# A change to a kernel

A Trainium2 kernel in raw Bass. Each change is traced through the code before it is run; then its result is given, and at the end why.

## The inputs

From the reference program:

~~~python
D_MODEL = 2048
BATCH = 1
SEQ = 256
DEPTH = 1
ATTN_HEADS = 8
HEAD_DIM = 128
ATTN_WIDTH = ATTN_HEADS * HEAD_DIM
CONV_WIDTH = D_MODEL // 2
CONV_K = 3
MOBA_BLOCK = 256
MOBA_TOP_K = 3
QUERY_CHUNK = 64
D_FF = 4 * D_MODEL
PLE_DIM = 256
RMS_EPS = 1e-6
IN_SIZES = (ATTN_WIDTH, ATTN_WIDTH, ATTN_WIDTH, CONV_WIDTH, CONV_WIDTH, CONV_WIDTH, D_MODEL, D_MODEL)
IN_COLS = sum(IN_SIZES)
N_MIXERS = 2
N_META = 16
CONV_WIDTH_2 = 31
HEAD_DIM_2 = 64
N_HEADS = D_MODEL // HEAD_DIM_2
N_KV_HEADS = N_HEADS // 8
GROUP = N_HEADS // N_KV_HEADS
WINDOW = 128
BLOCK = 128
N_BUCKETS = 32
MAX_DISTANCE = 128
D_FF_2 = ((8 * D_MODEL + 3 * 256 - 1) // (3 * 256)) * 256
QKV_WIDTH = (N_HEADS + 2 * N_KV_HEADS) * HEAD_DIM_2
LN_EPS = 1e-5
NEG_INF = -1e30
_drawn_inputs = setup_inputs
def setup_inputs(seed=0):
    out = dict(first_inputs(seed))
    for name, value in second_inputs(seed + 1).items():
        if name != "x":
            out[name + "_2"] = value
    return out
def setup_inputs(seed=0):
    import zlib
    import numpy as np
    out = dict(_drawn_inputs(seed))
    spreads = {}
    factors = {'g_q': 8.0,
     'g_k': 8.0,
     'g_ple': 8.0,
     'conv_b_in_2': 4.461,
     'conv_b_dw_2': 2.784,
     'conv_ln_g_2': 4.317,
     'conv_ln_b_2': 4.998,
     'conv_b_out_2': 3.063,
     'norm_mix_pre_2': 4.579,
     'norm_mix_post_2': 5.173,
     'norm_ffn_pre_2': 4.368,
     'norm_ffn_post_2': 6.367}
    for name, (base, spread) in spreads.items():
        noise = np.random.default_rng([zlib.crc32(name.encode()), seed]).standard_normal(out[name].shape)
        drawn = base * np.exp(spread * noise) if base else spread * noise
        out[name] = jnp.asarray(drawn.astype(out[name].dtype))
    for name, factor in factors.items():
        out[name] = (out[name] * factor).astype(out[name].dtype)
    return out
~~~

## The kernel

This version passes the check below. Parts that the changes do not touch are left out, as marked.

~~~python
from contextlib import ExitStack
import concourse.bass as bass
from concourse import mybir
F32 = mybir.dt.float32
F32R = mybir.dt.float32r
ALU = mybir.AluOpType
ACT = mybir.ActivationFunctionType
AX_X = mybir.AxisListType.X
ds = bass.ds
P = 128
D = 2048
T = 256
KT = D // P
HEADS, HD = 8, 128
# ... lines 15 to 18 left out
META = 16
TM = T + META
TAPS2 = 31
# ... lines 22 to 40 left out
    at, hp, unit = {}, 0, 0
    for name, n, per in sizes:
# ... lines 43 to 46 left out
def two_block_kernel(nc, io, out):
    at, _, UNITS = plan()
    with ExitStack() as ctx:
        def sb(name, shape, dt=F32, where=ctx):
            return where.enter_context(nc.sbuf_tensor(name, shape, dt))
        def sem(name):
            return ctx.enter_context(nc.semaphore(name))
        r = sb("r", [P, KT, T])
        A = sb("A", [P, KT, 2 * TM], F32R)
        B = sb("B", [P, KT, 2 * T], F32R)
# ... lines 57 to 59 left out
        work = sb("work", [P, 12804])
# ... lines 61 to 67 left out
        ident = sb("ident", [P, P])
        ones_r = sb("ones_r", [P, P], F32R)
        three = sb("three", [P, 1])
        gv = sb("gv", [P, 2, P])
        taps2 = sb("taps2", [P, KT, TAPS2])
# ... lines 73 to 75 left out
            S = sb("S", [P, 3 * P], F32, early)
# ... lines 77 to 81 left out
        gp = ctx.enter_context(nc.psum_tensor("gp", [P, 4, 512], F32))
        xp = ctx.enter_context(nc.psum_tensor("xp", [P, 4, 512], F32))
        ones = ones_r[:].bitcast(F32)
        sq_parts = B[:, KT - 2:KT, :]
        def part(M, which, i, n):
            a = which * (TM if M is A else T)
            return M[:, i:i + n, a:a + T] if isinstance(i, int) else M[:, ds(i, n), a:a + T]
        def both_parts(M, kt):
            return M[:, kt, :].rearrange("p (a t) -> p a t", a=2)[:, :, 0:T]
        def area(a, n, w):
            return work[:, a:a + n * w].rearrange("p (n w) -> p n w", n=n)
        qkv = work[:, 0:24 * T].rearrange("p (a h t) -> p a h t", a=3, h=HEADS)
        qkv_flat = area(0, 24, T)
        GA = area(24 * T, KT, T)
        cr = area(40 * T, CT, T)
        cin = area(48 * T, 2, T + 2)
        GC = area(0, KT, T)
# ... lines 99 to 110 stand in the diff
        F = area(0, KT, T)
        ot = work[:, KT * T:3 * KT * T].rearrange("p (a d) -> p a d", a=2)
        vec = {}
        for row, name in enumerate(["g_mix", "g_mlp", "g_ple"]):
            vec[name] = (0, 16 * row)
        vec["b_in"], vec["b_dw"], vec["ln_g"], vec["ln_b"] = (0, 48), (0, 80), (0, 96), (0, 112)
        for row, name in enumerate(["b_out", "mix_pre", "mix_post", "ffn_pre", "ffn_post"]):
            vec[name] = (1, 16 * row)
        vec["g_q"], vec["g_k"], vec["w_conv"] = (1, 80), (1, 81), (1, 82)
        def col(name, i):
            half, c = vec[name]
            return gv[:, half, ds(c + i, 1)]
        loaded = [sem(f"loaded{i}") for i in range(RING)]
        hi_ready, lo_ready, unit_used = sem("hi_ready"), sem("lo_ready"), sem("unit_used")
        cross_out, evacuated = sem("cross_out"), sem("evacuated")
        x_loaded = [sem(f"x_loaded{i}") for i in range(4)]
        v_loaded, late_loaded, gain_loaded = sem("v_loaded"), sem("late_loaded"), sem("gain_loaded")
        consts, consts0 = sem("consts"), sem("consts0")
        x_turned, x_hi, h1_ready = sem("x_turned"), sem("x_hi"), sem("h1_ready")
        vec_turned, vec_ready = sem("vec_turned"), sem("vec_ready")
        acc_ready, squared = sem("acc_ready"), sem("squared")
        stat_ready, var_ready, root_ready = sem("stat_ready"), sem("var_ready"), sem("root_ready")
        inverse_ready = sem("inverse_ready")
        newton, rstd_ready = sem("newton"), sem("rstd_ready")
        r_updated, r_hi, r_ready = sem("r_updated"), sem("r_hi"), sem("r_ready")
        qk_sq, qk_sum, qk_var, qk_ln, qk_root = sem("qk_sq"), sem("qk_sum"), sem("qk_var"), sem("qk_ln"), sem("qk_root")
        qk_newton, qk_rstd, qk_hat, vh_ready = sem("qk_newton"), sem("qk_rstd"), sem("qk_hat"), sem("vh_ready")
        scored, masked, maxed, neg_max, expd = sem("scored"), sem("masked"), sem("maxed"), sem("neg_max"), sem("expd")
        inv_sum, probs, turned, pt_copied = sem("inv_sum"), sem("probs"), sem("turned"), sem("pt_copied")
        pv_done, attn_hi, attn_ready = sem("pv_done"), sem("attn_hi"), sem("attn_ready")
        qkv_ready, ga_ready, gc_ready = sem("qkv_ready"), sem("ga_ready"), sem("gc_ready")
        cc_normed, cin_ready, cr_step = sem("cc_normed"), sem("cin_ready"), sem("cr_step")
        cb_normed, cb_mul, cb_hi, conv1_ready = sem("cb_normed"), sem("cb_mul"), sem("cb_hi"), sem("conv1_ready")
        ga_sig, ga_y, gc_sig, gc_y = sem("ga_sig"), sem("ga_y"), sem("gc_sig"), sem("gc_y")
# ... lines 145 to 150 stand in the diff
        c2_normed, c2_sig, c2_ready, c2_pad = sem("c2_normed"), sem("c2_sig"), sem("c2_ready"), sem("c2_pad")
        tap_done, v_ready = sem("tap_done"), sem("v_ready")
        ln_sq, ln_summed = sem("ln_sq"), sem("ln_summed")
        mean_ready, centred, ln_normed, ln_silu, ln_hi, ln_ready = (sem("mean_ready"), sem("centred"), sem("ln_normed"),
                                                                    sem("ln_silu"), sem("ln_hi"), sem("ln_ready"))
        post_normed, post_sq, out_last = sem("post_normed"), sem("post_sq"), sem("out_last")
        glu_normed, glu_sig, glu_mul, glu_hi, glu_ready = (sem("glu_normed"), sem("glu_sig"), sem("glu_mul"),
                                                           sem("glu_hi"), sem("glu_ready"))
        out_ready, out_turned, stored = sem("out_ready"), sem("out_turned"), sem("stored")
        out_copied = [sem("out_copied0"), sem("out_copied1")]
        def tiles(w):
            return w.rearrange("o (k p) n -> p (o k) n", p=P)
        W = {n: tiles(io[n]) for n in ("w_in", "w_attn_out", "w_conv_out", "w_o", "w_up", "w_down", "w_ple_gate",
# ... lines 164 to 167 left out
        def _(sp):
# ... lines 169 to 176 left out
            def panels(phase, w, its, col0, first_it=0, row0=0):
                n0 = at[phase][1]
                with sp.Fori(first_it, its) as it:
                    for j in range(2):
                        panel(n0 + 8 * it + 4 * j, 0, w, row0, KT, col0 + (2 * it + j) * HPW)
            def pairs(phase, wa, ca, wb, cb, its):
                n0 = at[phase][1]
                with sp.Fori(0, its) as it:
                    panel(n0 + 8 * it, 0, wa, 0, KT, ca + it * HPW)
                    panel(n0 + 8 * it + 4, 0, wb, 0, KT, cb + it * HPW)
# ... lines 187 to 192 left out
            xv = io["x"].rearrange("b (a p) d -> p (b a) d", p=P)
# ... lines 194 to 205 left out
            sp.dma_start(p_raw, io["p"].rearrange("a b (k p) d -> p (a b k) d", p=P)).then_inc(late_loaded, 16)
            sp.wait_ge(vh_ready, HEADS)
            sp.dma_start(meta_raw, io["meta_tokens_2"]).then_inc(late_loaded, 16)
# ... lines 209 to 235 left out
        def _(pe):
            def step(hp, j, n0, M, kt0=0, units=4, slot0=0, ready=None, after=None, meta=False):
                for u in range(units):
# ... lines 239 to 244 left out
                    for k in range(4):
                        kt = kt0 + 4 * u + k
                        first, last = u == 0 and k == 0, u == units - 1 and k == 3
                        for m in range(2):
                            c = k * HPW + m * P
                            hi, lo = whi[:, slot, c:c + P], wlo[:, slot, c:c + P]
                            bank = gp[:, 2 * j + m, :]
                            if meta:
                                o = bank[:, 0:TM]
                                nc.tensor.matmul(o, hi, M[:, kt, 0:TM], start=first, stop=False)
                                nc.tensor.matmul(o, hi, M[:, kt, TM:2 * TM], start=False, stop=False)
                                done = nc.tensor.matmul(o, lo, M[:, kt, 0:TM], start=False, stop=last)
                            else:
                                nc.tensor.matmul(bank.rearrange("p (a t) -> p a t", a=2), hi, both_parts(M, kt),
                                                 start=first, stop=False)
                                done = nc.tensor.matmul(bank[:, T:2 * T], lo, M[:, kt, 0:T], start=False, stop=last)
                    done.then_inc(unit_used, 1)
# ... lines 262 to 264 left out
            def body(phase, it, M, ready, hooks=None, kt0=0, meta=False):
                hp0, n0 = at[phase]
                for j in range(2):
                    after = {u - 4 * j: f for u, f in (hooks or {}).items() if u // 4 == j}
                    step(hp0 + 2 * it + j, j, n0 + 8 * it + 4 * j, M, kt0, ready=ready, after=after, meta=meta)
            def column_sums(k):
                pe.wait_ge(acc_ready, 9 * (k + 1))
                nc.tensor.matmul(xp[:, 0, 0:T], ones, acc[:, 0:T], start=True, stop=False)
                nc.tensor.matmul(xp[:, 0, 0:T], ones, acc[:, T:2 * T], start=False, stop=True).then_inc(stat_ready, 1)
            pe.wait_ge(consts, 4)
            for c in range(4):
# ... lines 276 to 279 left out
                for kk in range(4):
                    for t in range(2):
                        kt = 4 * c + kk
                        o = (kk % 2) * T + t * P
                        done = nc.tensor.transpose(gp[:, 2 * j + kk // 2, o:o + P], xt[:, t, kt * P:kt * P + P], ident[:])
                done.then_inc(x_turned, 1)
# ... lines 286 to 299 stand in the diff
                def f():
                    pe.wait_ge(qk_sq, 3 * h + 3)
                    if past(h):
# ... lines 303 to 309 stand in the diff
                    if past(h):
# ... lines 311 to 345 stand in the diff
            for phase, kt0, ready in (("attn_out", 0, (attn_ready, HEADS, 0)), ("conv_out", CT, (conv1_ready, 0, 2))):
                hp0, n0 = at[phase]
                with pe.Fori(0, 2) as it:
                    for j in range(4):
                        step(hp0 + 4 * it + j, j % 2, n0 + 8 * it + 2 * j, B, kt0, 2, 2 * (j % 2), ready)
            pe.wait_ge(late_loaded, 32)
            for k in range(2):
                for t in range(2):
                    nc.tensor.transpose(xp[:, 1, k * T + t * P:k * T + t * P + P], p_raw[:, t, k * P:k * P + P], ident[:])
            for k in range(KT):
                done = nc.tensor.transpose(xp[:, 2, k * META:(k + 1) * META], meta_raw[:, k * P:k * P + P],
                                           ident[0:META, 0:META])
# ... lines 358 to 367 stand in the diff
                pe.wait_ge(lo_ready, n0 + u + 1)
                for j in range(2):
                    pe.wait_ge(evacuated, XSLOTS + hp0 + 2 * u + j - 1)
                    for k in range(2):
                        for m in range(2):
# ... lines 373 to 375 left out
                            done = nc.tensor.matmul(gp[:, 2 * j + m, T:2 * T], wlo[:, u, c:c + P], pT[:, k, 0:T],
                                                    start=False, stop=(k == 1))
                    done.then_inc([ple_half, unit_used][j], 1)
            column_sums(1)
            with pe.Fori(0, 4) as rnd:
                for phase, M, ready in (("up0", B, (r_ready, 0, 4)), ("down0", A, (hidden_ready, 8 * rnd, 2))):
# ... lines 382 to 389 left out
            def conv2(it, after=None):
                hp0, n0 = at["conv2"]
                for j in range(2):
                    step(hp0 + 2 * it + j, j, n0 + 8 * it + 4 * j, A, ready=(r_ready, 32, 4), meta=True,
# ... lines 394 to 398 left out
            for h in range(8):
                pe.wait_ge(v_ready, h + 1)
                for m in range(2):
                    done = nc.tensor.matmul(xp[:, 0, 0:T], ones, V[:, 2 * h + m, :], start=(h + m == 0), stop=(h + m == 8))
            done.then_inc(stat_ready, 1)
            for h in range(8):
                pe.wait_ge(ln_sq, h + 1)
                for m in range(2):
                    done = nc.tensor.matmul(xp[:, 1, 0:T], ones, [sq, acc][h % 2][:, m * T:m * T + T],
                                            start=(h + m == 0), stop=(h + m == 8))
                done.then_inc(ln_summed if h < 7 else stat_ready, 1)
# ... lines 410 to 412 left out
            body("glu0", 0, A, (r_ready, 48, 4), {6: [lambda: column_sums(5)]})
# ... lines 414 to 430 left out
            for c in range(4):
# ... lines 432 to 434 left out
                for t in range(2):
                    for kk in range(4):
                        bank = (gp if c < 2 else xp)[:, 2 * (c % 2) + t, kk * P:kk * P + P]
                        done = nc.tensor.transpose(bank, r[:, 4 * c + kk, t * P:t * P + P], ident[:])
                done.then_inc(out_turned, 1)
        @block.scalar
        def _(act):
            def take_hi(n, q, slot):
                act.wait_ge(loaded[slot], 16 * q + 16)
                if not isinstance(n, int) or n >= RING:
                    act.wait_ge(unit_used, n - RING + 1)
                nc.scalar.activation(whi[:, slot, :], stage[:, slot, :], ACT.Copy).then_inc(hi_ready, 1)
            def convert(n0, q0, units=4, slot0=0):
                for u in range(units):
                    if not isinstance(n0, int) or n0 + u + RING < UNITS:
                        take_hi(n0 + u + RING, q0 + 1 + (slot0 + u) // RING, (slot0 + u) % RING)
            def take_cross(hp, j, units_done, waited=None, bias=None):
                act.wait_ge(*(waited or (unit_used, units_done)))
                act.wait_ge(evacuated, XSLOTS + hp)
                if bias is None:
                    nc.scalar.activation(cross[:], gp[:, 2 * j:2 * j + 2, T:2 * T], ACT.Copy).then_inc(cross_out, 1)
# ... lines 456 to 459 left out
            def body(phase, it, tail, units=None):
                hp0, n0 = at[phase]
                for j in range(2):
                    n = n0 + 8 * it + 4 * j
                    for u in range(4):
                        take_hi(n + RING + u, n0 // RING + 2 * it + j + 1, u)
                        if units and 4 * j + u in units:
                            for f in units[4 * j + u]:
                                f()
                    take_cross(hp0 + 2 * it + j, j, n + 4)
                    tail(it, j)
            def none(it, j):
                pass
# ... lines 473 to 489 stand in the diff
            for c in range(4):
                act.wait_ge(x_turned, c + 1)
                j = c % 2
                nc.scalar.activation(r[:, 4 * c:4 * c + 4, :].rearrange("p (a b) t -> p a (b t)", a=2),
                                     gp[:, 2 * j:2 * j + 2, :], ACT.Copy).then_inc(evacuated, 1)
                act.wait_ge(evacuated, c + 1)
# ... lines 496 to 505 stand in the diff
                def roots():
                    act.wait_ge(qk_var, h + 1)
                    if past(h):
                        act.wait_ge(qk_hat, 2 * h)
# ... lines 510 to 564 stand in the diff
                hp0, n0 = at[phase]
                with act.Fori(0, 2) as it:
                    for j in range(4):
                        n = n0 + 8 * it + 2 * j
                        convert(n, n0 // RING + 2 * it, 2, 2 * j)
# ... lines 570 to 572 left out
            nc.scalar.activation(pT[:, :, 0:T], xp[:, 1, :].rearrange("p (k t) -> p k t", k=2), ACT.Copy).then_inc(late_hi, 1)
            nc.scalar.activation(metaT[:].rearrange("p k t -> p (k t)"), xp[:, 2, 0:KT * META], ACT.Copy).then_inc(late_hi, 1)
            def hi_of_r(c0, M, gain, hp):
                act.wait_ge(r_updated, c0 + hp + 1)
                for m in range(2):
                    nc.scalar.activation(part(M, 0, 2 * hp + m, 1), r[:, ds(2 * hp + m, 1), :], ACT.Copy,
# ... lines 579 to 591 left out
            def ffn1(rnd, last):
                hp0, n0 = at["up0"]
                with act.Fori(0, 4) as it:
                    for j in range(2):
# ... lines 596 to 599 left out
                        nc.scalar.activation(part(A, 0, 4 * it + 2 * j, 2), s[:, j, :, 0:T], ACT.Copy).then_inc(up_hi, 1)
# ... lines 601 to 611 left out
            def gate_tail(it, j):
                hp = 2 * it + j
                act.wait_ge(gate_normed, hp + 1)
                nc.scalar.activation(s[:, j, :, 0:T], s[:, j, :, 0:T], ACT.Sigmoid).then_inc(gate_sig, 1)
                hi_of_r(40, A, "mix_pre", hp)
            body("gate", 0, root_first(2, gate_tail))
            act.wait_ge(meta_step, 6)
            nc.scalar.activation(A[:, :, T:TM], metaT, ACT.Copy).then_inc(meta_hi, 1)
            with act.Fori(1, 4) as it:
                body("gate", it, gate_tail)
            def conv2(it, first=False):
                hp0, n0 = at["conv2"]
                for j in range(2):
# ... lines 625 to 630 left out
                    nc.scalar.activation(s[:, j, :, :], gp[:, 2 * j:2 * j + 2, 0:TM], ACT.Copy).then_inc(evacuated, 1)
# ... lines 632 to 634 left out
                for m in range(2):
                    nc.scalar.activation(s[:, 1, m, :], s[:, 1, m, :], ACT.Sigmoid,
                                         bias=col("b_in", KT + 2 * it + m)).then_inc(c2_sig, 1)
# ... lines 638 to 667 left out
            def glu(rnd, it, hp_done=0):
                def tail(it, j):
                    if j == 1:
# ... lines 671 to 674 left out
                        nc.scalar.activation(root[:].rearrange("p (m t) -> p m t", m=2), s[:, 0, :, 0:T],
                                             ACT.Sigmoid).then_inc(glu_sig, 1)
                        act.wait_ge(glu_mul, 2 * c + 2)
                        nc.scalar.activation(B[:, ds(2 * it, 2), 0:T], s[:, 0, :, 0:T], ACT.Copy).then_inc(glu_hi, 1)
# ... lines 679 to 695 left out
            for c in range(4):
                act.wait_ge(out_turned, c + 1)
                bank = (gp if c < 2 else xp)[:, 2 * (c % 2), :]
                nc.scalar.activation(ot[:, 0, 512 * c:512 * c + 512], bank, ACT.Copy).then_inc(out_copied[0], 1)
# ... lines 700 to 705 left out
        def _(dve):
# ... lines 707 to 714 left out
            def add_up(hp, j, dst):
                dve.wait_ge(cross_out, hp + 1 - no_cross[0])
                nc.vector.tensor_tensor(dst, gp[:, 2 * j:2 * j + 2, 0:T], cross[:], ALU.add).then_inc(evacuated, 1)
# ... lines 718 to 721 left out
            def body(phase, it, tail, units=None):
                hp0, n0 = at[phase]
                for j in range(2):
                    for u in range(4):
                        take_lo(n0 + 8 * it + 4 * j + RING + u, u)
                        if units and 4 * j + u in units:
                            for f in units[4 * j + u]:
                                f()
                    tail(hp0 + 2 * it + j, it, j)
            def variance(k, n, eps, bank=0):
                dve.wait_ge(stat_ready, n + 1)
                nc.vector.tensor_scalar(var[:, 0:T], xp[:, bank, 0:T], 4.0 / D, 4.0 * eps, ALU.mult, ALU.add).then_inc(var_ready, 1)
# ... lines 734 to 741 left out
                nc.vector.scalar_tensor_tensor(t, t, 3.0, y, ALU.add, ALU.mult).then_inc(rstd_ready, 1)
# ... lines 743 to 749 left out
            dve.wait_ge(vec_ready, 1)
            for c in range(4):
                for kt in range(4 * c, 4 * c + 4):
                    dve.wait_ge(x_hi, kt + 1)
                    nc.vector.scalar_tensor_tensor(A[:, kt, TM:TM + T], r[:, kt, :], col("g_mix", kt),
                                                   A[:, kt, 0:T].bitcast(F32), ALU.mult, ALU.subtract).then_inc(h1_ready, 1)
                take_lo(c, c)
            def normed_into(dst, ready, first=None):
                def tail(hp, it, j):
                    d = dst(it, j)
                    add_up(hp, j, d)
                    if first and j == 0 and isinstance(it, int) and it == 0:
# ... lines 762 to 764 left out
            def past(h):
                return not isinstance(h, int) or h >= 1
            def norms(h):
                def variances():
                    dve.wait_ge(qk_sum, h + 1)
# ... lines 770 to 777 stand in the diff
                        dve.wait_ge(scored, h)
# ... lines 779 to 784 stand in the diff
                        dve.wait_ge(turned, h)
                    nc.vector.tensor_tensor(S[:], xp[:, 1, 0:3 * P], mask[:], ALU.add).then_inc(masked, 1)
                    dve.wait_ge(masked, h + 1)
                    nc.vector.tensor_reduce(small[:, 0, 0:1], S[:, 0:P], AX_X, ALU.max).then_inc(maxed, 1)
# ... lines 789 to 819 stand in the diff
                    return
                four = s[:].rearrange("p j m t -> p (j m) t")[:, :, 0:T]
                nc.vector.tensor_tensor(four, four, by_rstd(4), ALU.mult).then_inc(cc_normed, 1)
                dve.wait_ge(cc_normed, it + 1)
                nc.vector.tensor_tensor(cin[:, :, 2:T + 2], s[:, 0, :, 0:T], s[:, 1, :, 0:T], ALU.mult).then_inc(cin_ready, 1)
                dve.wait_ge(cin_ready, it + 1)
                for tap in range(3):
                    for m in range(2):
                        o, i = cr[:, ds(2 * it + m, 1), :], cin[:, m:m + 1, tap:tap + T]
                        w = col("w_conv", 8 * tap + 2 * it + m)
                        if tap == 0:
                            nc.vector.tensor_scalar(o, i, w, None, ALU.mult).then_inc(cr_step, 1)
                        else:
                            dve.wait_ge(cr_step, 6 * it + 2 * (tap - 1) + m + 1)
# ... lines 834 to 841 stand in the diff
                nc.vector.tensor_tensor(t, t, by_rstd(), ALU.mult).then_inc(cb_normed, 1)
                dve.wait_ge(cb_normed, 2 * it + j + 1)
                dve.wait_ge(cr_step, 24)
                nc.vector.tensor_tensor(t, t, cr[:, ds(4 * it + 2 * j, 2), :], ALU.mult).then_inc(cb_mul, 1)
# ... lines 846 to 852 stand in the diff
                body("gc", it, gc_tail)
            def attn_out_tail(hp, h, j):
                t, g = s[:, j, :, 0:T], GA[:, ds(2 * h, 2), :]
                add_up(hp, j, t)
                dve.wait_ge(ga_sig, h + 1)
                nc.vector.tensor_tensor(g, g, t, ALU.mult).then_inc(ga_y, 1)
            def conv_out_tail(hp, h, j):
                t = s[:, j, :, 0:T]
                add_up(hp, j, t)
                dve.wait_ge(gc_sig, h + 1)
                nc.vector.tensor_tensor(t, t, GC[:, ds(2 * h, 2), :], ALU.mult).then_inc(gc_y, 1)
                dve.wait_ge(gc_y, h + 1)
                dve.wait_ge(ga_y, 8)
                nc.vector.tensor_tensor(t, t, GA[:, ds(2 * h, 2), :], ALU.add).then_inc(merged, 1)
                dve.wait_ge(merged_hi, h + 1)
                nc.vector.tensor_tensor(part(A, 1, 2 * h, 2), t, part(A, 0, 2 * h, 2).bitcast(F32),
# ... lines 869 to 876 left out
            nc.vector.tensor_tensor(pT[:, :, T:2 * T], xp[:, 1, :].rearrange("p (k t) -> p k t", k=2),
                                    pT[:, :, 0:T].bitcast(F32), ALU.subtract).then_inc(p_ready, 1)
            def update_r(hp, h, j, c0, M, gain):
                t, rr = s[:, j, :, 0:T], r[:, ds(2 * h, 2), :]
                add_up(hp, j, t)
# ... lines 882 to 887 stand in the diff
            for u in range(4):
                for j in range(2):
                    add_up(hp0 + 2 * u + j, j, PP[:, 4 * u + 2 * j:4 * u + 2 * j + 2, :])
                take_lo(n0 + u + RING, u)
            variance(1, 1, RMS_EPS)
            dve.wait_ge(meta_sum, 1)
            nc.vector.tensor_scalar(var[:, T:TM], xp[:, 1, 0:META], 4.0 / D, 4.0 * RMS_EPS, ALU.mult, ALU.add).then_inc(meta_var, 1)
            def ffn1(rnd, last):
                hp0, n0 = at["up0"]
                with dve.Fori(0, 4) as it:
                    for j in range(2):
# ... lines 899 to 906 left out
                        nc.vector.tensor_tensor(part(A, 1, 4 * it + 2 * j, 2), t, part(A, 0, 4 * it + 2 * j, 2).bitcast(F32),
# ... lines 908 to 916 left out
            def gate_tail(hp, it, j):
                h, t, rr = 2 * it + j, s[:, j, :, 0:T], r[:, ds(4 * it + 2 * j, 2), :]
                add_up(hp, j, t)
                if j == 0 and isinstance(it, int):
# ... lines 921 to 925 left out
                nc.vector.tensor_tensor(rr, rr, t, ALU.add).then_inc(r_updated, 1)
                lo_of_r(16, A, "mix_pre", h)
# ... lines 928 to 931 left out
            def conv2(it, first=False):
# ... lines 933 to 938 left out
                for m in range(2):
                    dve.wait_ge(c2_sig, 2 * it + m + 1)
                    o = cin2[:, ds(2 * it + m, 1), :]
                    for dst, a, b in ((o[:, :, PAD2 + META:LEN2], 0, T), (o[:, :, PAD2:PAD2 + META], T, TM)):
                        last = nc.vector.scalar_tensor_tensor(dst, s[:, 0, m:m + 1, a:b], col("b_in", 2 * it + m),
# ... lines 944 to 947 left out
                for tap in range(TAPS2):
                    for m in range(2):
                        o = odd[:, m:m + 1, :] if tap % 2 else V[:, ds(2 * it + m, 1), :]
                        i, w = cin2[:, ds(2 * it + m, 1), tap:tap + T], taps2[:, ds(2 * it + m, 1), tap]
                        done = 2 * TAPS2 * it + 2 * tap + m
                        if tap == 0:
                            nc.vector.tensor_scalar(o, i, w, col("b_dw", 2 * it + m), ALU.mult, ALU.add).then_inc(tap_done, 1)
                        elif tap == 1:
                            nc.vector.tensor_scalar(o, i, w, None, ALU.mult).then_inc(tap_done, 1)
                        else:
                            dve.wait_ge(tap_done, done - 3)
                            nc.vector.scalar_tensor_tensor(o, i, w, o, ALU.mult, ALU.add).then_inc(tap_done, 1)
                dve.wait_ge(tap_done, 2 * TAPS2 * it + 2 * TAPS2)
                v = V[:, ds(2 * it, 2), :]
                nc.vector.tensor_tensor(v, v, odd, ALU.add).then_inc(v_ready, 1)
# ... lines 963 to 968 left out
            nc.vector.tensor_scalar(var[:, T:2 * T], xp[:, 0, 0:T], 1.0 / D, None, ALU.mult).then_inc(mean_ready, 1)
# ... lines 970 to 1023 left out
            def back_tail(first):
                def tail(hp, it, j):
# ... lines 1026 to 1028 left out
                    else:
                        t = s[:, j, :, 0:T]
                        add_up(hp, j, t)
                        nc.vector.tensor_tensor(f, f, t, ALU.add).then_inc(r_updated, 1)
# ... lines 1033 to 1051 left out
            for h in range(OUT_POOL, 8):
                dve.wait_ge(post_normed, 16 + 2 * h + 2)
                o = r[:, 2 * h:2 * h + 2, :]
                nc.vector.tensor_tensor(o, o, F[:, 2 * h:2 * h + 2, :], ALU.add).then_inc(out_last, 1)
# ... lines 1056 to 1060 left out
        def _(pool):
            nc.gpsimd.memset(ident[:], 0.0).then_inc(consts0, 1)
# ... lines 1063 to 1082 left out
            def add_squares(k, h, src, nsq):
# ... lines 1084 to 1086 left out
                nc.gpsimd.tensor_tensor(acc[:], acc[:], sq[:], ALU.add).then_inc(acc_ready, 1)
# ... lines 1088 to 1093 left out
            def attention(h):
                pool.wait_ge(qkv_ready, 8)
                nc.gpsimd.tensor_tensor(two(sq), qkv[:, 0:2, ds(h, 1), :].rearrange("p a h t -> p (a h) t"),
                                        qkv[:, 0:2, ds(h, 1), :].rearrange("p a h t -> p (a h) t"), ALU.mult).then_inc(qk_sq, 1)
                nc.gpsimd.tensor_tensor(two(sq_parts[:, 0, :]), qkv[:, 0:2, ds(h, 1), :].rearrange("p a h t -> p (a h) t"),
                                        qkv[:, 0:2, ds(h, 1), :].rearrange("p a h t -> p (a h) t"), ALU.mult).then_inc(qk_sq, 1)
# ... lines 1100 to 1114 left out
                nc.gpsimd.tensor_copy(vh[:].unsqueeze(1), qkv[:, 2, ds(h, 1), :]).then_inc(vh_ready, 1)
# ... lines 1116 to 1124 left out
            nc.gpsimd.tensor_tensor(meta_sq, metaT, metaT, ALU.mult).then_inc(meta_step, 1)
# ... lines 1126 to 1129 left out
            nc.gpsimd.tensor_tensor(mt, my, my, ALU.mult).then_inc(meta_step, 1)
            pool.wait_ge(meta_step, 2)
            nc.gpsimd.tensor_tensor(mt, mt, mv, ALU.mult).then_inc(meta_step, 1)
            pool.wait_ge(meta_step, 3)
            nc.gpsimd.tensor_tensor(mt, three[:].broadcast_to([P, META]), mt, ALU.subtract).then_inc(meta_step, 1)
            pool.wait_ge(meta_step, 4)
            nc.gpsimd.tensor_tensor(my, my, mt, ALU.mult)
            half, c = vec["mix_pre"]
            nc.gpsimd.tensor_tensor(metaT, metaT, gv[:, half, c:c + KT].unsqueeze(2).broadcast_to([P, KT, META]),
                                    ALU.mult).then_inc(meta_step, 1)
            pool.wait_ge(meta_step, 5)
            nc.gpsimd.tensor_tensor(metaT, metaT, my.unsqueeze(1).broadcast_to([P, KT, META]), ALU.mult).then_inc(meta_step, 1)
            squares_of_r(2, 32, 16)
            pool.wait_ge(meta_hi, 1)
            nc.gpsimd.tensor_tensor(A[:, :, TM + T:2 * TM], metaT, A[:, :, T:TM].bitcast(F32), ALU.subtract).then_inc(meta_ready, 1)
# ... lines 1145 to 1166 left out
            for h in range(9):
                if h < 8:
                    pool.wait_ge(post_normed, 2 * h + 2)
                    o = r[:, 2 * h:2 * h + 2, :]
                    nc.gpsimd.tensor_tensor(o, o, U[:, 2 * h:2 * h + 2, :], ALU.add).then_inc(r_updated, 1)
                if h >= 1:
                    pool.wait_ge(post_sq, h)
                    pool.wait_ge(acc_ready, 9 * 5 + h)
                    nc.gpsimd.tensor_tensor(acc[:], acc[:], sq[:], ALU.add).then_inc(acc_ready, 1)
# ... lines 1176 to 1179 left out
            for h in range(OUT_POOL):
                pool.wait_ge(post_normed, 16 + 2 * h + 2)
                o = r[:, 2 * h:2 * h + 2, :]
                nc.gpsimd.tensor_tensor(o, o, F[:, 2 * h:2 * h + 2, :], ALU.add).then_inc(out_ready, 1)
# ... lines 1184 to 1187 left out
def kernel(**inputs):
# ... lines 1189 to 1193 left out
    arrays, io = {}, {}
    for name in _INS:
        a = _np.ascontiguousarray(inputs[name])
        arrays[f"in_{name}"] = a
        io[name] = nc.dram_tensor(f"in_{name}", a.shape, _mybir.dt.from_np(a.dtype), kind="ExternalInput").ap()
# ... lines 1199 to 1202 left out
~~~

## The check

Each version is built for the chip and then run in the instruction-level simulator with its race detector on. The run must end, and the outputs must be finite and agree with the reference within bounds. A version can fail by a data race, a semaphore race, a deadlock, NaN or inf, wrong values, a read of memory that it has not written, or a refusal by the build. The simulator fills memory that was never written with NaN and refuses most reads of bytes that still belong to an earlier tile. The race detector takes semaphore waits and drains, with what follows from them, as order. Queue order serves between TensorE's matmuls and transposes, except in the row-tile case below; on another engine it does not order a compute instruction's write after an earlier compute instruction's read, whatever the distance. It also counts as data races, when nothing orders them, two engines on one PSUM bank and 32-partition quadrant, reads included; two matmuls from different row tiles of one tiling mode into one bank and quadrant; and two Pool instructions in which different Q7 cores both read or both write the same 16 partitions, the cores being counted from each operand's start partition. A wait on an engine's compute instruction covers its earlier compute instructions. Most reads of SBUF or PSUM bytes last written under another tensor's name are refused, padding included.

## Change 1, to the kernel above

~~~diff
--- before.py
+++ after.py
@@ -99,12 +99,13 @@
         PP = area(24 * T, KT, T)
         first_gain = work[0:KT, 2 * P:3 * P]
         xt = work[:, 24 * T:40 * T].rearrange("p (a d) -> p a d", a=2)
-        V1, V2 = work[:, 0:P], work[:, P:2 * P]
+        V1, V2 = work[:, 40 * T:40 * T + P], work[:, 40 * T + P:40 * T + 2 * P]
         taps_raw = work[0:TAPS2, 4096:4096 + D]
         meta_raw = work[0:META, 16 * T:16 * T + D]
         p_raw = work[:, 40 * T:42 * T].rearrange("p (a d) -> p a d", a=2)
         metaT = work[:, 42 * T:43 * T].rearrange("p (k t) -> p k t", t=META)
         meta_sq = work[:, 43 * T:44 * T].rearrange("p (k t) -> p k t", t=META)
+        meta_acc = work[:, 44 * T:44 * T + META]
         cin2 = area(0, KT, LEN2)
         V = area(KT * LEN2, KT, T)
         U = area(KT * LEN2 + KT * T, KT, T)
@@ -145,6 +146,7 @@
         merged, merged_hi, merged_ready = sem("merged"), sem("merged_hi"), sem("merged_ready")
         late_turned, late_hi, p_ready, ple_half = sem("late_turned"), sem("late_hi"), sem("p_ready"), sem("ple_half")
         meta_step, meta_sum, meta_var, meta_act = sem("meta_step"), sem("meta_sum"), sem("meta_var"), sem("meta_act")
+        meta_acc_ready = sem("meta_acc_ready")
         meta_hi, meta_ready = sem("meta_hi"), sem("meta_ready")
         up_step, up_hi, hidden_ready = sem("up_step"), sem("up_hi"), sem("hidden_ready")
         gate_normed, gate_sig, gate_mul = sem("gate_normed"), sem("gate_sig"), sem("gate_mul")
@@ -286,14 +288,6 @@
                 if c == 0:
                     pe.wait_ge(gain_loaded, 16)
                     nc.tensor.transpose(xp[:, 1, 0:KT], first_gain, ident[0:KT, 0:KT]).then_inc(vec_turned, 1)
-            pe.wait_ge(v_loaded, 16 * 18)
-            pe.wait_ge(vec_ready, 1)
-            nc.tensor.transpose(xp[:, 0, 0:P], V1, ident[:])
-            nc.tensor.transpose(xp[:, 0, P:P + 106], V2[0:106, :], ident[0:106, 0:106]).then_inc(vec_turned, 1)
-            for k in range(KT):
-                done = nc.tensor.transpose(xp[:, 1, k * TAPS2:(k + 1) * TAPS2], taps_raw[:, k * P:k * P + P],
-                                           ident[0:TAPS2, 0:TAPS2])
-            done.then_inc(vec_turned, 1)
             def past(h):
                 return not isinstance(h, int) or h >= 1
             def norms(h):
@@ -303,7 +297,7 @@
                         pe.wait_ge(qk_var, h)
                     nc.tensor.matmul(xp[:, 0, :], ones_r[:], sq_parts[:, 0, :], start=True, stop=False)
                     nc.tensor.matmul(xp[:, 0, :], ones_r[:], sq_parts[:, 1, :], start=False, stop=True).then_inc(qk_sum, 1)
-                return {4: [f]}
+                return f
             def scores(h):
                 def f():
                     pe.wait_ge(qk_hat, 2 * h + 2)
@@ -311,35 +305,51 @@
                         pe.wait_ge(masked, h)
                     nc.tensor.matmul(xp[:, 1, 0:P], qk[:, 0, 0:P], qk[:, 1, 0:P], start=True, stop=True)
                     nc.tensor.matmul(xp[:, 1, P:3 * P], qk[:, 0, P:T], qk[:, 1, :], start=True, stop=True).then_inc(scored, 1)
-                def turn():
+                return f
+            def turn(h):
+                def f():
                     pe.wait_ge(probs, 2 * h + 2)
                     pe.wait_ge(vh_ready, h + 1)
                     if past(h):
-                        pe.wait_ge(attn_ready, h)
+                        pe.wait_ge(pt_copied, 2 * h)
                     for c in range(3):
                         nc.tensor.transpose(xp[:, 2, c * P:c * P + P], S[:, c * P:c * P + P], ident[:])
                     nc.tensor.transpose(xp[:, 3, 0:P], vh[:, 0:P], ident[:])
                     nc.tensor.transpose(xp[:, 3, P:2 * P], vh[:, P:2 * P], ident[:]).then_inc(turned, 1)
-                return {2: [f], 6: [turn]}
+                return f
             def output(h):
                 def f():
                     pe.wait_ge(pt_copied, 2 * h + 2)
+                    if past(h):
+                        pe.wait_ge(attn_ready, h)
                     nc.tensor.matmul(xp[:, 3, T:2 * T], vt[:, 0:P], PT[:, 0:2 * P], start=True, stop=False)
                     nc.tensor.matmul(xp[:, 3, T + P:2 * T], vt[:, P:2 * P], PT[:, 2 * P:3 * P], start=False,
                                      stop=True).then_inc(pv_done, 1)
-                return {0: [f]}
+                return f
+            def beside(i):
+                if not isinstance(i, int):
+                    return {3: [turn(i - 1)], 4: [scores(i), norms(i + 1)], 5: [output(i - 1)]}
+                return {3: [turn(i - 1)] if i else [], 4: ([scores(i)] if i < HEADS else []) + ([norms(i + 1)] if i + 1 < HEADS else []),
+                        5: [output(i - 1)] if i else []}
             h1 = (h1_ready, 0, 4)
             body("qkv", 0, A, h1, {4: [lambda: column_sums(0)]})
+            pe.wait_ge(v_loaded, 16 * 18)
+            nc.tensor.transpose(xp[:, 2, 0:P], V1, ident[:])
+            nc.tensor.transpose(xp[:, 2, P:P + 106], V2[0:106, :], ident[0:106, 0:106]).then_inc(vec_turned, 1)
+            for k in range(KT):
+                done = nc.tensor.transpose(xp[:, 3, k * TAPS2:(k + 1) * TAPS2], taps_raw[:, k * P:k * P + P],
+                                           ident[0:TAPS2, 0:TAPS2])
+            done.then_inc(vec_turned, 1)
             with pe.Fori(1, 5) as it:
                 body("qkv", it, A, h1)
-            body("qkv", 5, A, h1, norms(0))
-            body("ga", 0, A, h1, {**scores(0), **norms(1)})
+            body("qkv", 5, A, h1, {4: [norms(0)]})
+            body("ga", 0, A, h1, beside(0))
             with pe.Fori(1, 4) as it:
-                body("ga", it, A, h1, {**output(it - 1), **scores(it), **norms(it + 1)})
+                body("ga", it, A, h1, beside(it))
             with pe.Fori(0, 3) as it:
-                body("ccx", it, A, h1, {**output(it + 3), **scores(it + 4), **norms(it + 5)})
-            body("ccx", 3, A, h1, {**output(6), **scores(7)})
-            body("cb", 0, A, h1, output(7))
+                body("ccx", it, A, h1, beside(it + 4))
+            body("ccx", 3, A, h1, beside(7))
+            body("cb", 0, A, h1, beside(8))
             body("cb", 1, A, h1)
             with pe.Fori(0, 4) as it:
                 body("gc", it, A, h1)
@@ -358,10 +368,8 @@
             done.then_inc(late_turned, 1)
             with pe.Fori(0, 4) as it:
                 body("w_o", it, A, (merged_ready, 0, 2))
-            pe.wait_ge(meta_step, 1)
-            for k in range(KT):
-                done = nc.tensor.matmul(xp[:, 1, 0:META], ones, meta_sq[:, k, :], start=(k == 0), stop=(k == KT - 1))
-            done.then_inc(meta_sum, 1)
+            pe.wait_ge(meta_acc_ready, 1)
+            nc.tensor.matmul(xp[:, 1, 0:META], ones, meta_acc, start=True, stop=True).then_inc(meta_sum, 1)
             pe.wait_ge(p_ready, 1)
             hp0, n0 = at["ple"]
             for u in range(4):
@@ -473,17 +481,19 @@
             def root_of(k):
                 act.wait_ge(inverse_ready, k + 1)
                 nc.scalar.activation(root[:, 0:T], root[:, 0:T], ACT.Sqrt).then_inc(root_ready, 1)
+            act.dma_start(first_gain, io["g_mix"].rearrange("o (k p) -> (o k) p", p=P)).then_inc(gain_loaded, 16)
             order = [("g_mix", 0, 0), ("g_mlp", 0, 16), ("g_ple", 0, 32), ("conv_b_in_2", 0, 48), ("conv_b_dw_2", 0, 80),
                      ("conv_ln_g_2", 0, 96), ("conv_ln_b_2", 0, 112), ("conv_b_out_2", 1, 0), ("norm_mix_pre_2", 1, 16),
                      ("norm_mix_post_2", 1, 32), ("norm_ffn_pre_2", 1, 48), ("norm_ffn_post_2", 1, 64), ("g_q", 1, 80),
                      ("g_k", 1, 81)]
             act.dma_start(first_gain, io["g_mix"].rearrange("o (k p) -> (o k) p", p=P)).then_inc(gain_loaded, 16)
-            for name, half, row in order:
+            def load_vector(name, half, row):
                 n = io[name].shape[1] // P
                 act.dma_start([V1, V2][half][row:row + n, :], io[name].rearrange("o (k p) -> (o k) p", p=P)).then_inc(v_loaded, 16)
-            for t in range(3):
+            def load_conv(t):
                 act.dma_start(V2[82 + 8 * t:90 + 8 * t, :], io["w_conv"][0, t:t + 1, :].rearrange("o (k p) -> (o k) p", p=P)).then_inc(v_loaded, 16)
-            act.dma_start(taps_raw, io["conv_w_dw_2"].rearrange("o t d -> (o t) d")).then_inc(v_loaded, 16)
+            vectors = [lambda a=a: load_vector(*a) for a in order] + [lambda t=t: load_conv(t) for t in range(3)]
+            vectors.append(lambda: act.dma_start(taps_raw, io["conv_w_dw_2"].rearrange("o t d -> (o t) d")).then_inc(v_loaded, 16))
             act.wait_ge(vec_turned, 1)
             nc.scalar.activation(gv[:, 0, 0:KT], xp[:, 1, 0:KT], ACT.Copy).then_inc(vec_ready, 1)
             act.wait_ge(vec_ready, 1)
@@ -496,10 +506,6 @@
                 for kt in range(4 * c, 4 * c + 4):
                     nc.scalar.activation(A[:, kt, 0:T], r[:, kt, :], ACT.Copy, scale=col("g_mix", kt)).then_inc(x_hi, 1)
                 take_hi(c, 0, c)
-            act.wait_ge(vec_turned, 3)
-            nc.scalar.activation(gv[:, 0, KT:P], xp[:, 0, KT:P], ACT.Copy)
-            nc.scalar.activation(gv[:, 1, 0:106], xp[:, 0, P:P + 106], ACT.Copy)
-            nc.scalar.activation(taps2[:].rearrange("p k t -> p (k t)"), xp[:, 1, 0:KT * TAPS2], ACT.Copy).then_inc(vec_ready, 1)
             def past(h):
                 return not isinstance(h, int) or h >= 1
             def norms(h):
@@ -510,55 +516,68 @@
                     nc.scalar.activation(root[:], var[:], ACT.Ln).then_inc(qk_ln, 1)
                     act.wait_ge(qk_ln, h + 1)
                     nc.scalar.activation(root[:], root[:], ACT.Exp, scale=-0.5).then_inc(qk_root, 1)
-                return {6: [roots]}
-            def scores(h):
+                return roots
+            def exponentials(h):
                 def exps():
                     act.wait_ge(neg_max, h + 1)
                     for qt, (a, b) in enumerate(((0, P), (P, 3 * P))):
                         nc.scalar.activation(S[:, a:b], S[:, a:b], ACT.Exp, bias=small[:, 1, qt:qt + 1], scale=SCALE,
                                              accum_out=small[:, 2, qt:qt + 1]).then_inc(expd, 1)
+                return exps
+            def turn(h):
                 def copies():
                     act.wait_ge(turned, h + 1)
                     if past(h):
                         act.wait_ge(pv_done, h)
                     nc.scalar.activation(PT[:], xp[:, 2, 0:3 * P], ACT.Copy).then_inc(pt_copied, 1)
                     nc.scalar.activation(vt[:], xp[:, 3, 0:2 * P], ACT.Copy).then_inc(pt_copied, 1)
-                return {4: [exps], 7: [copies]}
+                return copies
             def output(h):
                 def hi():
                     act.wait_ge(pv_done, h + 1)
                     nc.scalar.activation(B[:, ds(h, 1), 0:T], xp[:, 3:4, T:2 * T], ACT.Copy).then_inc(attn_hi, 1)
-                return {1: [hi]}
+                return hi
+            def beside(i):
+                if not isinstance(i, int):
+                    return {4: [turn(i - 1)], 6: [output(i - 1), norms(i + 1)], 7: [exponentials(i)]}
+                return {4: [turn(i - 1)] if i else [], 6: ([output(i - 1)] if i else []) + ([norms(i + 1)] if i + 1 < HEADS else []),
+                        7: [exponentials(i)] if i < HEADS else []}
             def root_first(k, tail):
                 def f(it, j):
                     if j == 0:
                         root_of(k)
                     tail(it, j)
                 return f
-            body("qkv", 0, root_first(0, none))
+            body("qkv", 0, root_first(0, none), {u: vectors[3 * u:3 * u + 3] for u in range(6)})
+            act.wait_ge(vec_turned, 3)
+            nc.scalar.activation(gv[:, 0, KT:P], xp[:, 2, KT:P], ACT.Copy)
+            nc.scalar.activation(gv[:, 1, 0:106], xp[:, 2, P:P + 106], ACT.Copy)
+            nc.scalar.activation(taps2[:].rearrange("p k t -> p (k t)"), xp[:, 3, 0:KT * TAPS2], ACT.Copy).then_inc(vec_ready, 1)
             with act.Fori(1, 5) as it:
                 body("qkv", it, none)
-            body("qkv", 5, none, norms(0))
-            body("ga", 0, none, {**scores(0), **norms(1)})
+            body("qkv", 5, none, {6: [norms(0)]})
+            body("ga", 0, none, beside(0))
             with act.Fori(1, 4) as it:
-                body("ga", it, none, {**output(it - 1), **scores(it), **norms(it + 1)})
+                body("ga", it, none, beside(it))
             with act.Fori(0, 3) as it:
-                body("ccx", it, none, {**output(it + 3), **scores(it + 4), **norms(it + 5)})
-            body("ccx", 3, none, {**output(6), **scores(7)})
+                body("ccx", it, none, beside(it + 4))
+            body("ccx", 3, none, beside(7))
             def cb_tail(it, j):
                 hp = 2 * it + j
                 act.wait_ge(cb_mul, hp + 1)
                 nc.scalar.activation(B[:, ds(CT + 2 * hp, 2), 0:T], s[:, j, :, 0:T], ACT.Copy).then_inc(cb_hi, 1)
-            body("cb", 0, cb_tail, output(7))
+            body("cb", 0, cb_tail, beside(8))
             body("cb", 1, cb_tail)
+            def gc_tail(it, j):
+                o = GC[:, ds(4 * it + 2 * j, 2), :]
+                act.wait_ge(gc_ready, 2 * it + j + 1)
+                nc.scalar.activation(o, o, ACT.Sigmoid).then_inc(gc_sig, 1)
             with act.Fori(0, 4) as it:
-                body("gc", it, none)
+                body("gc", it, gc_tail)
             def attn_out_tail(hp, j):
                 act.wait_ge(ga_ready, 8)
                 nc.scalar.activation(GA[:, ds(2 * hp, 2), :], GA[:, ds(2 * hp, 2), :], ACT.Sigmoid).then_inc(ga_sig, 1)
             def conv_out_tail(hp, j):
-                act.wait_ge(gc_ready, 8)
-                nc.scalar.activation(GC[:, ds(2 * hp, 2), :], GC[:, ds(2 * hp, 2), :], ACT.Sigmoid).then_inc(gc_sig, 1)
                 act.wait_ge(merged, hp + 1)
                 nc.scalar.activation(part(A, 0, 2 * hp, 2), s[:, j % 2, :, 0:T], ACT.Copy).then_inc(merged_hi, 1)
             for phase, tail in (("attn_out", attn_out_tail), ("conv_out", conv_out_tail)):
@@ -770,8 +789,8 @@
                     if past(h):
                         dve.wait_ge(qk_rstd, h)
                     nc.vector.tensor_scalar(var[:], xp[:, 0, :], 4.0 / HD, 4.0 * RMS_EPS, ALU.mult, ALU.add).then_inc(qk_var, 1)
-                return {5: [variances]}
-            def scores(h):
+                return variances
+            def hat(h):
                 def hats():
                     dve.wait_ge(qk_rstd, h + 1)
                     if past(h):
@@ -779,6 +798,8 @@
                     for i, g in enumerate(("g_q", "g_k")):
                         nc.vector.scalar_tensor_tensor(qk[:, i:i + 1, :], qkv[:, i, ds(h, 1), :], col(g, 0),
                                                        root[:, i * T:(i + 1) * T].unsqueeze(1), ALU.mult, ALU.mult).then_inc(qk_hat, 1)
+                return hats
+            def scores(h):
                 def maxima():
                     dve.wait_ge(scored, h + 1)
                     if past(h):
@@ -789,31 +810,37 @@
                     nc.vector.tensor_reduce(small[:, 0, 1:2], S[:, P:3 * P], AX_X, ALU.max).then_inc(maxed, 1)
                     dve.wait_ge(maxed, 2 * h + 2)
                     nc.vector.tensor_scalar(small[:, 1, :], small[:, 0, :], -SCALE, None, ALU.mult).then_inc(neg_max, 1)
+                return maxima
+            def probability(h):
                 def probabilities():
                     dve.wait_ge(expd, 2 * h + 2)
                     nc.vector.reciprocal(small[:, 3, :], small[:, 2, :]).then_inc(inv_sum, 1)
                     dve.wait_ge(inv_sum, h + 1)
                     for qt, (a, b) in enumerate(((0, P), (P, 3 * P))):
                         nc.vector.tensor_scalar(S[:, a:b], S[:, a:b], small[:, 3, qt:qt + 1], None, ALU.mult).then_inc(probs, 1)
-                return {1: [hats], 3: [maxima], 5: [probabilities]}
+                return probabilities
             def output(h):
                 def lo():
                     dve.wait_ge(attn_hi, h + 1)
                     nc.vector.tensor_tensor(B[:, ds(h, 1), T:2 * T], xp[:, 3:4, T:2 * T], B[:, ds(h, 1), 0:T].bitcast(F32),
                                             ALU.subtract).then_inc(attn_ready, 1)
-                return {2: [lo]}
-            def merge(*hooks):
-                return {u: [f for h in hooks for f in h.get(u, [])] for u in range(8)}
+                return lo
+            def beside(i):
+                if not isinstance(i, int):
+                    return {1: [probability(i - 1), hat(i)], 5: [norms(i + 1)], 6: [scores(i)], 7: [output(i - 1)]}
+                return {1: ([probability(i - 1)] if i else []) + ([hat(i)] if i < HEADS else []),
+                        5: [norms(i + 1)] if i + 1 < HEADS else [], 6: [scores(i)] if i < HEADS else [],
+                        7: [output(i - 1)] if i else []}
             qkv_tail = normed_into(lambda it, j: qkv_flat[:, ds(4 * it + 2 * j, 2), :], qkv_ready,
                                    lambda: variance(0, 0, RMS_EPS))
             body("qkv", 0, qkv_tail)
             with dve.Fori(1, 5) as it:
                 body("qkv", it, qkv_tail)
-            body("qkv", 5, qkv_tail, norms(0))
+            body("qkv", 5, qkv_tail, {5: [norms(0)]})
             ga_tail = normed_into(lambda it, j: GA[:, ds(4 * it + 2 * j, 2), :], ga_ready)
-            body("ga", 0, ga_tail, merge(scores(0), norms(1)))
+            body("ga", 0, ga_tail, beside(0))
             with dve.Fori(1, 4) as it:
-                body("ga", it, ga_tail, merge(output(it - 1), scores(it), norms(it + 1)))
+                body("ga", it, ga_tail, beside(it))
             def ccx_tail(hp, it, j):
                 add_up(hp, j, s[:, j, :, 0:T])
                 if j == 0:
@@ -834,8 +861,8 @@
                             nc.vector.scalar_tensor_tensor(o, i, w, o, ALU.mult, ALU.add).then_inc(cr_step, 1)
             dve.wait_ge(consts, 5)
             with dve.Fori(0, 3) as it:
-                body("ccx", it, ccx_tail, merge(output(it + 3), scores(it + 4), norms(it + 5)))
-            body("ccx", 3, ccx_tail, merge(output(6), scores(7)))
+                body("ccx", it, ccx_tail, beside(it + 4))
+            body("ccx", 3, ccx_tail, beside(7))
             def cb_tail(hp, it, j):
                 t = s[:, j, :, 0:T]
                 add_up(hp, j, t)
@@ -846,7 +873,7 @@
                 dve.wait_ge(cb_hi, 2 * it + j + 1)
                 o = ds(CT + 4 * it + 2 * j, 2)
                 nc.vector.tensor_tensor(B[:, o, T:2 * T], t, B[:, o, 0:T].bitcast(F32), ALU.subtract).then_inc(conv1_ready, 2)
-            body("cb", 0, cb_tail, output(7))
+            body("cb", 0, cb_tail, beside(8))
             body("cb", 1, cb_tail)
             gc_tail = normed_into(lambda it, j: GC[:, ds(4 * it + 2 * j, 2), :], gc_ready)
             with dve.Fori(0, 4) as it:
@@ -882,6 +909,8 @@
                 nc.vector.tensor_tensor(rr, rr, t, ALU.add).then_inc(r_updated, 1)
                 if M is not None:
                     lo_of_r(c0, M, gain, h)
+            dve.wait_ge(meta_step, 1)
+            nc.vector.tensor_reduce(meta_acc, meta_sq.rearrange("p k t -> p t k"), AX_X, ALU.add).then_inc(meta_acc_ready, 1)
             with dve.Fori(0, 4) as it:
                 body("w_o", it, lambda hp, it, j: update_r(hp, 2 * it + j, j, 0, B, "g_mlp"))
             hp0, n0 = at["ple"]
~~~

### Trace

1. Hunks in order.
   - V1 and V2 move from `work[:, 0:256]` to `work[:, 40 * T...]`, that is 10240:10496. `meta_acc` appears at 11264:11280.
   - Semaphore `meta_acc_ready` is new.
   - PE: the vector and tap transposes move after `body("qkv", 0, ...)`, from xp banks 0/1 to 2/3. Hooks now return functions, and `beside(i)` schedules them. `turn` swaps its `attn_ready` wait for `pt_copied`, and `output` gains the `attn_ready` wait.
   - PE: sixteen meta matmuls become one over `meta_acc`.
   - ACT: a `first_gain` DMA is added above `order`, and vector loads become hooks of qkv 0. The gv/taps2 copies move after qkv 0, and the gc sigmoid moves into a `gc_tail`.
   - DVE: hooks split in the same way, and a `meta_acc` reduce is added before w_o.

2. New bytes of V1/V2: 10240:10496. `xt` is 24T:40T, or 6144:10240, so it ends where V1 starts. `cr` is 40T:48T and is first written in ccx, long after the transposes; `p_raw` loads later. `first_gain` stays at 256:384 on partitions 0:16, so the move separates it from V2. `taps_raw` at 4096:6144 overlaps qkv rows 16 to 23, written from trip 4. PE reads it before trip 1, so the evacuations of trip 4 follow through PE's completed matmuls. No clash is found here.

3. Count of `v_loaded`: `order` has 14 entries, conv 3, taps 1, total 18. Hooks `vectors[3 * u:3 * u + 3]` for u in 0..5 give 18. PE waits `16 * 18` after qkv 0. ACT issues the last three at u=5 after `take_hi` for that unit, which needs only PE's earlier units. There is no cycle with PE's wait, which stands after its eight units.

4. `gain_loaded`. The hunk reads:
   `+ act.dma_start(first_gain, io["g_mix"]...).then_inc(gain_loaded, 16)`,
   then `order = [...]`, then the unmarked context line `act.dma_start(first_gain, io["g_mix"]...).then_inc(gain_loaded, 16)`.
   The context line is not removed, so does the after-version issue both? It does: no `-` stands on the second, and the deleted text is only `for name, half, row in order:` and the loops. Two DMAs from the ACT queue therefore write the same 16 rows, `work[0:KT, 2 * P:3 * P]`.

5. What orders the two? Between them stands only the Python list `order`, with no wait. The Trainium skill's DMA page says two DMAs through the same engine or queue are not ordered; only the completion semaphore gives order. Both writes can be in flight together, so there is a write against a write on identical bytes. The data is equal, but the check counts accesses, not values.

6. The reader: `pe.wait_ge(gain_loaded, 16)` then `nc.tensor.transpose(xp[:, 1, 0:KT], first_gain, ...)`. The semaphore now reaches 32. Sixteen can come from the first DMA, the second, or a mix of their engines' increments, the case the same page warns of with two in-flight DMAs on one semaphore. So PE's read is also unordered with the second DMA's write. The wait itself can be met by different increments, so a semaphore race exists beside the data race. Nothing printed waits for 32. Later DVE writes of qkv row 1 (256:511) also lie over these bytes, with order only through that same wait.

7. Attention pipeline, i=1. DVE unit 1 runs probability(0) then hat(1). PE unit 3 turn(0) waits `probs` 2, and ACT unit 4 copies PT and vt. PE unit 4 scores(1) waits `qk_hat` 4. PE unit 5 output(0) waits `pt_copied` 2, ACT unit 6 takes hi, DVE unit 7 takes lo. Each wait points to an earlier unit or to a producer in the same trip, so no cycle shows.

8. Bank 3: may turn(1) in trip 2 write while DVE's lo(0) reads it? turn(1) waits `probs` 4, produced by DVE in trip 2 after lo(0) at unit 7 of trip 1. A wait on an engine's compute instruction covers its earlier compute instructions, and lo(0) itself waited for ACT's hi. That closes it despite the dropped `attn_ready` wait. Bank 1: maxima(1) at unit 6 writes S after `turned` 1. For the last trip, `beside(8)` gives turn(7) and output(7) only.

9. Banks 2/3 for the vector turns: ACT reads them after `vec_turned` 3, ahead of its later copies. PE's first turn(0) depends on ACT's exponentials, which follow those copies, so it is ordered. `col("g_q")` in hat(0) follows `qk_rstd`, whose chain passes ACT's roots after the gv copies.

10. `gc_tail` on ACT waits `gc_ready` 2*it+j+1 after its cross copy, which DVE needs first; it runs. `meta_acc`: reduce over `"p t k"` sums k to 16 values per partition, written before PE reads through `meta_acc_ready`. The Pool lines before `meta_sq` are left out, so whether DVE's earlier `meta_step` wait can stall w_o is not decided here.

11. Weighing: the duplicate `first_gain` DMA is certain on every schedule and lies at the very start. Both forms follow from it. The write-on-write overlap arises as soon as the second DMA moves data, whereas PE's ambiguous wait comes only after its x transposes of c=0. The forecast is a data race reported on `first_gain`, with the semaphore race on `gain_loaded` the nearest alternative.

Verdict before the run: it fails with a data race (chance of passing: 4 in 100).

### Result

The version failed with a data race.

~~~text
RaceCondition: Single-core race (core 0)
WRITE(work) without proper synchronization with prior op WRITE(work) that updates gain_loaded to 16, but this WRITE only waited on gain_loaded >= 0. Both are SDMA packets (numbered per (queue, engine) ring, over the whole run, in the order their producers registered them): prior is packets on HWDGE queue of Activation (qActDynamicHW) engines 0,1,2,3,4,5,6,7,8,9,10,11,12,13,14,15 (#0 on engine 0); current is packets on HWDGE queue of Activation (qActDynamicHW) engines 0,1,2,3,4,5,6,7,8,9,10,11,12,13,14,15 (#1 on engine 0): same ring (engine 0), but no packet from #0 up to (not including) #1 car [cut]
Prior Instruction I-6737 : ACT DMACopy out=[dt.float32@work_set+256:[[12804, 16], [1, 128]]] in=[dt.float32@in_g_mix_set:[[128, 16], [1, 128]]] queue=qActDynamicHW mode=Copy oob_is_err=True cce_op=AluOpType.bypass single_packet=False ant_dge_precooked=True  update:S[gain_loaded]+=16
Current Instruction I-6738 : ACT DMACopy out=[dt.float32@work_set+256:[[12804, 16], [1, 128]]] in=[dt.float32@in_g_mix_set:[[128, 16], [1, 128]]] queue=qActDynamicHW mode=Copy oob_is_err=True cce_op=AluOpType.bypass single_packet=False ant_dge_precooked=True  update:S[gain_loaded]+=16
~~~

## Trying a fix

Step 4 found it. I-6737 and I-6738 are the `first_gain` DMAs above and below `order`, each writing 16 rows of 128 floats at `work_set+256`. The second waited only on `gain_loaded` >= 0. One issue suffices, so the lower copy goes and the early one stays.

~~~diff
--- before.py
+++ after.py
@@ -487,5 +487,4 @@
                      ("norm_mix_post_2", 1, 32), ("norm_ffn_pre_2", 1, 48), ("norm_ffn_post_2", 1, 64), ("g_q", 1, 80),
                      ("g_k", 1, 81)]
-            act.dma_start(first_gain, io["g_mix"].rearrange("o (k p) -> (o k) p", p=P)).then_inc(gain_loaded, 16)
             def load_vector(name, half, row):
                 n = io[name].shape[1] // P
~~~

One DMA now writes `first_gain` and `gain_loaded` ends at 16, exactly what PE awaits, so the write pair and the ambiguous count both vanish. The 18 increments of `v_loaded` are untouched. The main risk is a fault hidden until now: DVE's `meta_step` wait before `w_o` could deadlock if left-out Pool lines put squares of `r` ahead of `meta_sq`. The attention waits appear closed, so a pass is likelier. Chance of passing: 80 in 100.

The patched version passed the check.

The run confirms the repair and shows no second fault behind it. The patched version was not run on a chip. The patch cures the fault: one DMA writes `first_gain`, so 16 on `gain_loaded` can come only from it. It gives up no overlap and no part of the change. The deadlock that the forecast feared, a guess at left-out Pool lines, did not occur. No other place to mend shows.

## Why change 1 failed

Before the change, one DMA wrote `first_gain`, so nothing had to order it against another. The deciding rule is in the message and in the Trainium skill's DMA page: a shared queue or ring does not order two writes; a wait on the first one's completion semaphore does.

The two writes carry equal bytes, so their order alone changes no value. The shared semaphore can still do harm on a chip: increments reach 32 in all, and 16 may be a mix of both DMAs' engine increments before every row has landed. PE's `transpose` of `first_gain` could then read stale rows, as the same page measured for two in-flight DMAs on one semaphore. For this kernel that is not run.

The trace in hindsight. Steps 4 and 5 decided it, and they hold on the deciding point: the unmarked context line survives, and nothing waits between the two DMAs. Step 2 is false in "the move separates it from V2": the old `V2` was `work[:, P:2 * P]`, columns 128:256, and `first_gain` is 256:384, so they were already disjoint. Step 4's list of deleted text omits the `act.dma_start(taps_raw, ...)` line, which `vectors.append` brings back. Step 8's "turn(7) and output(7) only" holds on PE and ACT; on DVE `beside(8)` also gives `probability(7)`. None of these slips touches the verdict.

Step 6's second fault, the mixed count on `gain_loaded`, is named by no run; the patched version lacks it, having one DMA and 16 increments. Step 10 left open a stall that rested on left-out Pool lines; the patched version, which keeps the `meta_step` wait, shows none. It also passes with the pipeline of steps 7 to 9.

To carry over. When a diff inserts a `dma_start` in an earlier place, check that the old copy is marked as removed; if both remain, look for a completion wait between them and recount what the shared semaphore's threshold then proves.
